# A change to a kernel

A Trainium2 kernel in raw Bass. Each change is traced through the code before it is run; then its result is given, and at the end why.

## The inputs

From the reference program:

~~~python
D_MODEL = 1024
BATCH = 1
SEQ = 1024
DEPTH = 2
N_A = max(1, DEPTH // 2)
N_B = DEPTH - N_A
D_CONV = D_MODEL
CONV_K = 3
N_HEADS = 16
HEAD_DIM = D_MODEL // N_HEADS
D_ATTN = N_HEADS * HEAD_DIM
Q_BLOCK = 128
EPS = 1e-6
DEPTH_2 = 1
N_MIXERS = 2
N_MEM = 256
MIX_WIDTH = D_MODEL
MEM_HEADS = 4
MEM_WIDTH = MIX_WIDTH // 4
MEM_HEAD_DIM = MEM_WIDTH // MEM_HEADS
MAIN_WIDTH = MIX_WIDTH - MEM_WIDTH
MLA_HEADS = 12
QK_NOPE = 64
QK_ROPE = 32
V_HEAD = MAIN_WIDTH // MLA_HEADS
Q_LORA = (3 * D_MODEL) // 8
KV_LORA = D_MODEL // 4
ROPE_THETA = 10000.0
FNET_GROUPS = 4
FNET_GROUP_DIM = MAIN_WIDTH // FNET_GROUPS
MLA_IN = Q_LORA + KV_LORA + QK_ROPE + MEM_WIDTH + MIX_WIDTH
FNET_IN = MAIN_WIDTH + MEM_WIDTH + MIX_WIDTH
_drawn_inputs = setup_inputs
def setup_inputs(seed=0):
    out = dict(first_inputs(seed))
    for name, value in second_inputs(seed + 1).items():
        if name != "x":
            out[name + "_2"] = value
    return out
def setup_inputs(seed=0):
    import zlib
    import numpy as np
    out = dict(_drawn_inputs(seed))
    spreads = {}
    factors = {'a_mod_b': 3.899,
     'a_norm_g': 3.713,
     'kv_mod_b': 8.0,
     'kv_norm_g': 8.0,
     'b_mod_b': 8.0,
     'b_norm_g': 8.0,
     'final_norm_g': 2.879,
     'norm_g_l0_2': 8.0,
     'q_norm_g_l0_2': 8.0,
     'kv_norm_g_l0_2': 8.0,
     'mem_norm_g_l0_2': 8.0,
     'final_norm_g_2': 2.791}
    for name, (base, spread) in spreads.items():
        noise = np.random.default_rng([zlib.crc32(name.encode()), seed]).standard_normal(out[name].shape)
        drawn = base * np.exp(spread * noise) if base else spread * noise
        out[name] = __import__('jax').numpy.asarray(drawn.astype(out[name].dtype))
    for name, factor in factors.items():
        out[name] = (out[name] * factor).astype(out[name].dtype)
    return out
~~~

## The kernel

This version passes the check below. Parts that the changes do not touch are left out, as marked.

~~~python
import math
from contextlib import ExitStack
import numpy as np
import concourse.bass as bass
import concourse.mybir as mybir
F32 = mybir.dt.float32
F32R = mybir.dt.float32r
I32 = mybir.dt.int32
ALU = mybir.AluOpType
ACT = mybir.ActivationFunctionType
AX = mybir.AxisListType
P = 128
D = 1024
KT = D // P
TOK = 1024
HALF = 512
EPS = 1e-6
HEAD = 64
SB_HEADS = 16
MLA_HEADS = 12
ROPE = 32
RH = ROPE // 2
MEM_HEADS = 4
N_MEM = 256
Q_LORA_T = 3
KV_LORA_T = 2
GATE0 = 8
L0_COLS = [0, 128, 256, 384, 512, 640, 672, 800] + [928 + P * j for j in range(8)]
STAGES = [("a_in", 32), ("a_out", 8), ("kv", 16), ("qz", 16), ("b_out", 8), ("l0", 16),
          ("uq", 9), ("ukv", 12), ("mem", 4), ("l0_out", 8)]
FIRST = {}
_n = 0
for _name, _count in STAGES:
    FIRST[_name] = _n
    _n += _count
CHUNKS = _n
COUNT = dict(STAGES)
KTILES = {"uq": Q_LORA_T, "ukv": KV_LORA_T}
VECTORS = [("c", 8), ("a_b", 24), ("kv_b", 16), ("b_b", 24), ("a_g", 8), ("kv_g", 8), ("b_g", 8),
           ("f1_g", 8), ("l0_g", 8), ("q_g", 3), ("ckv_g", 2), ("mem_g", 8), ("f2_g", 8),
           ("conv", 24), ("freq", 1)]
COL = {}
_n = 0
for _name, _count in VECTORS:
    COL[_name] = _n
    _n += _count
NVEC = _n
TWO_PI = 2.0 * math.pi
C1 = 6.28125
C2 = float(np.float32(np.round((TWO_PI - C1) * 2.0 ** 23) / 2.0 ** 23))
C3 = TWO_PI - C1 - C2
MAGIC = 1.5 * 2.0 ** 23
PI_F = float(np.nextafter(np.float32(math.pi), np.float32(0)))
SLOT_W = TOK + 4
LOOP = True
def repeat(eng, first, end, body):
    if LOOP and end - first > 1:
        with eng.Fori(first, end) as i:
            body(i)
    else:
        for i in range(first, end):
            body(i)
def build(nc, wall, vecs, xT, mod_a, mod_rest, pos, memT, out):
    ctx = ExitStack()
    def sb(name, shape, dt=F32):
        return ctx.enter_context(nc.sbuf_tensor(name, shape, dt))
    def sem(name):
        return ctx.enter_context(nc.semaphore(name))
    def dram(name, shape):
        return nc.dram_tensor(name, shape, F32, kind="Internal").ap()
    y_d = dram("y_d", [KT, P, TOK])
    kv_d = dram("kv_d", [2 * D, TOK])
    qz_d = dram("qz_d", [2 * D, TOK])
    o_d = dram("o_d", [D, TOK])
    l0_d = dram("l0_d", [16 * P, TOK])
    q2_d = dram("q2_d", [9 * P, TOK])
    qr_d = dram("qr_d", [2, MLA_HEADS * RH, TOK])
    kr_d = dram("kr_d", [ROPE, TOK])
    kv2_d = dram("kv2_d", [MLA_HEADS * P, TOK])
    mkv_d = dram("mkv_d", [4 * P, N_MEM])
    br_d = dram("br_d", [D, TOK])
    cs_d = dram("cs_d", [2, 6 * RH, TOK])
    with ctx:
        R = sb("R", [P, KT * TOK])
        HH = sb("HH", [P, KT * TOK], F32R)
        HL = sb("HL", [P, KT * TOK], F32R)
        WST = sb("WST", [P, 2, D])
        WH = sb("WH", [P, 2, D], F32R)
        WL = sb("WL", [P, 2, D], F32R)
        ACC = sb("ACC", [P, 6, TOK])
        XS = sb("XS", [P, 3, TOK])
        SC = sb("SC", [P, 4, SLOT_W])
        QH = sb("QH", [P, 2, TOK], F32R)
        QL = sb("QL", [P, 2, TOK], F32R)
        VV = sb("VV", [P, TOK], F32R)
        VS = sb("VS", [P, 2, TOK], F32R)
        IDF = sb("IDF", [P, P])
        IDR = sb("IDR", [P, P], F32R)
        ONE = sb("ONE", [P, P])
        LATER = sb("LATER", [P, P])
        VEC = sb("VEC", [P, NVEC])
        CS = sb("CS", [P, KT])
        MOD = sb("MOD", [P, 64])
        GS = sb("GS", [P, 24])
        SM = sb("SM", [P, 4, 8])
        COLS = sb("COLS", [P, 8, 4])
        PS = ctx.enter_context(nc.psum_tensor("PS", [P, 8, HALF], F32))
# ... lines 108 to 145 left out
        tr_done = sem("tr_done")
        th_done = sem("th_done")
# ... lines 148 to 160 left out
        def rk(k):
            return R[:, bass.ds(k * TOK, TOK)]
        def hk(h, k, n=TOK):
            return h[:, k * TOK:k * TOK + n]
        def two(ap):
            return ap.rearrange("p (a b) -> p a b", a=2)
        def chunk_psum(par, ntok=TOK):
            return PS[:, 2 * par:2 * par + 2, :] if ntok == TOK else PS[:, 2 * par, 0:ntok]
        def like(ap, ntok=TOK):
            return two(ap) if ntok == TOK else ap
        def vcol(name, k=0, n=1):
            return VEC[:, COL[name] + k:COL[name] + k + n]
        def work(s, n=TOK):
            return SC[:, s, 0:n]
        def xs(s, n=TOK, rows=P):
            return XS[0:rows, s, 0:n]
        def tiles(t):
            return t.rearrange("(m p) n -> m p n", p=P)
        def mem_tile(k):
            return ACC[:, 4 + k // 4, (k % 4) * N_MEM:(k % 4 + 1) * N_MEM]
        def wall_at(g):
            return wall[bass.ds(g, 1)].rearrange("a p n -> (a p) n")
        XSN = {}
        at = [0, 0, 0]
        def plan(stage, slots, dmas=None):
            for n, s in enumerate(slots):
                at[s] += 16 * (dmas[n] if dmas else 1)
                XSN[stage, n] = (s, at[s])
# ... lines 189 to 200 left out
        def xs_count(stage, n0, per, i):
            s, c = XSN[stage, n0]
            if (stage, n0 + per) not in XSN:
                return s, c
            return s, c + (XSN[stage, n0 + per][1] - c) * i
# ... lines 206 to 211 left out
        for name, kts in [("a_in", 8), ("kv", 8), ("qz", 8), ("b_out", 8), ("x3", 8), ("l0", 8),
                          ("uq", 3), ("ukv", 2), ("mem", 8), ("l0_out", 8)]:
            T0[name] = tb
            tb += kts
        SQ, STAT, sq = {}, {}, 0
        for n, (name, c) in enumerate([("a_in", 8), ("kv", 8), ("x3", 8), ("l0", 8), ("uq", 3),
                                       ("ukv", 2), ("mem", 8), ("final", 8)]):
            SQ[name], STAT[name] = (sq, c, sq + n), n
            sq += c
        ES0, es = {}, [0, 0]
        for name in ("kv", "qz", "l0", "uq", "ukv", "mem"):
            ES0[name] = tuple(es)
            for m in range(COUNT[name]):
                es[m % 2] += 16
        ES_END = tuple(es)
        G0 = {"b_out": 0, "l0_out": 64}
        TABLE_STEPS = 18
        ROPE_STEPS = 6
        class Pass:
            def __init__(self, name, heads, rows, causal, scale, nk):
                self.name, self.heads, self.rows, self.causal = name, heads, rows, causal
                self.scale, self.nk, self.stacked = scale, nk, rows == HEAD
                self.nkt = [(t + 1 if causal else nk // P) for t in range(8)]
                self.halves = [(n + 3) // 4 for n in self.nkt]
                self.vsteps = (nk // P + 3) // 4
                self.before = [sum(self.halves[:t]) for t in range(8)]
                self.per = sum(self.halves)
        sbk = Pass("sb", SB_HEADS, HEAD, True, 1.0 / math.sqrt(HEAD), TOK)
        mla = Pass("mla", MLA_HEADS, HEAD + ROPE, False, 1.0 / math.sqrt(HEAD + ROPE), TOK)
        mmx = Pass("memory", MEM_HEADS, HEAD, False, 1.0 / math.sqrt(HEAD), N_MEM)
        heads = th = tl = soft = 0
        for a in (sbk, mla, mmx):
            a.head0, a.th0, a.tl0, a.soft0 = heads, th, tl, soft
            heads += a.heads
            th += a.heads * a.per
            tl += a.heads * (a.per + a.vsteps)
            soft += 0 if a.causal else 8 * a.heads
        def th_count(a, h, t, half):
            return a.th0 + h * a.per + a.before[t] + half + 1
        def tl_count(a, h, t, half, last=False):
            n = a.tl0 + h * (a.per + a.vsteps) + a.vsteps + a.before[t] + half + 1
            return n + (a.vsteps if t == 7 and not last else 0)
        def v_count(a, h, step, first=False):
            if first:
                return a.tl0 + step + 1
            return a.tl0 + (h - 1) * (a.per + a.vsteps) + a.vsteps + a.before[7] + step + 1
        def heads_of(eng, a, body):
            body(0, 0, True, False)
            body(1, 1, False, False)
            def pair(i):
                for j in range(2):
                    body(2 * i + j, j, False, False)
            repeat(eng, 1, a.heads // 2 - 1, pair)
            body(a.heads - 2, 0, False, False)
            body(a.heads - 1, 1, False, True)
        def keys_by_queries(H, a, t, half):
            lo, hi = 4 * half, min(a.nkt[t], 4 * half + 4)
            hf, q = t // 4, (t % 4) * P
            v = H[:, 4096 * hf:4096 * hf + 4096].rearrange("p (k q) -> p k q", q=HALF)
            return v[:, lo:hi, q:q + P], hi - lo
        def v_parity(a, step, j, first=False):
            if first:
                return (a.tl0 + step) % 2
            odd = (a.per + a.vsteps) % 2
            return (a.tl0 + odd * (1 - j) + a.vsteps + a.before[7] + step) % 2
        def parity(a, t, half, j=0, last=False):
            odd = (a.per + a.vsteps) % 2
            extra = a.vsteps if t == 7 and not last else 0
            return (a.tl0 + odd * j + a.vsteps + a.before[t] + half + extra) % 2
        block = ctx.enter_context(nc.Block())
        @block.sync
        def _(sp):
            def xs_load(slot, dst, src):
                sp.dma_start(dst, src).then_inc(xs_loaded[slot], 16)
            def load_chunk(g, par):
                sp.wait_ge(w_lo, g - 1)
                sp.dma_start(WST[:, par, :], wall_at(g)).then_inc(w_loaded[par], 16)
            def stream(first, end):
                if (end - first) % 2:
                    load_chunk(first, first % 2)
                    first += 1
                def pair(i):
                    for j in range(2):
                        load_chunk(first + 2 * i + j, (first + j) % 2)
                repeat(sp, 0, (end - first) // 2, pair)
# ... lines 297 to 309 left out
            def a_in(c, first):
                def mod_tile(i):
                    slot, _ = XSN["mod_rest", i]
                    if first and i < 3:
                        sp.wait_ge(tab_stored, 32)
                    else:
                        sp.wait_ge(mod_acc, 16 + 6 * c + i - 2)
                    xs_load(slot, xs(slot),
                            mod_rest[bass.ds(6 * c + i, 1)].rearrange("a p n -> (a p) n"))
                for i in range(4):
                    load_chunk(4 * c + i + 2, i % 2)
                    if i == 1 and not first:
                        sp.wait_ge(y_ready, c)
                        sp.dma_start(y_d[bass.ds(c - 1, 1)].rearrange("a p n -> (a p) n"), work(2))\
# ... lines 324 to 339 left out
            def rows(t, r, n):
                return t[bass.ds(r, n), :]
            def load_head(a, h):
                g = 3 * (a.head0 + h)
                sp.wait_ge(qk_lo, g - 2 if not (isinstance(h, int) and h == 0) else g)
                if a is mla:
                    xs_load(0, XS[0:HEAD, 0, :], rows(q2_d, HEAD * h, HEAD))
# ... lines 347 to 349 left out
                else:
                    for s in range(2):
                        xs_load(0, XS[HEAD * s:HEAD * s + HEAD, 0, :],
                                rows(qz_d, HEAD * h, HEAD) if a is sbk else
                                rows(l0_d, 6 * P + HEAD * h, HEAD))
                sp.wait_ge(qk_lo, g - 1 if not (isinstance(h, int) and h == 0) else g)
                if a is mla:
                    xs_load(1, XS[0:HEAD, 1, :], rows(kv2_d, P * h, HEAD))
# ... lines 358 to 363 left out
                for s in range(2):
# ... lines 365 to 367 left out
                    xs_load(2, XS[HEAD * s:HEAD * s + HEAD, 2, 0:a.nk], src)
            def store_out(a, h, hf, row0, dst):
                sp.wait_ge(oo_done, 2 * (a.head0 + h) + hf + 1)
                sp.dma_start(dst[bass.ds(row0 + HEAD * h, HEAD), hf * HALF:(hf + 1) * HALF],
                             ACC[0:HEAD, 2 + hf, 0:HALF]).then_inc(o_stored[hf], 16)
            def attend(a, dst, row0):
                load_head(a, 0)
                def head(h, j, first, last):
                    if not last:
                        load_head(a, h + 1)
                    if not first:
                        store_out(a, h - 1, 1, row0, dst)
                    store_out(a, h, 0, row0, dst)
                heads_of(sp, a, head)
                store_out(a, a.heads - 1, 1, row0, dst)
            def load_product(stage, name, product, gate0, gate_d, stored):
                for s in range(2):
                    sp.wait_ge(o_stored[s], 16 * stored)
                for k in range(8):
                    if k >= 2:
                        sp.wait_ge(t_ready, T0[name] + k - 1)
                    sp.dma_start(work(k % 2), gate_d[gate0 + k]).then_inc(gate_loaded[k % 2], 16)
                    if k >= 3:
                        sp.wait_ge(h_ready, H0[name] + k - 2)
                    xs_load(k % 3, xs(k % 3), product[k * P:(k + 1) * P, :])
# ... lines 393 to 407 left out
            for b in range(3):
# ... lines 409 to 416 left out
                for s in range(2):
                    sp.wait_ge(rope_seq, ROPE_STEPS * b + 3 * s + 3)
                    dst = kr_d[RH * s:RH * s + RH, :] if b == 2 else \
                        qr_d[s][6 * RH * b:6 * RH * b + n, :]
                    sp.dma_start(dst, SC[0:n, 2 + s, 0:TOK]).then_inc(rope_stored[s], 16)
            for k in range(KV_LORA_T):
                if k == 0:
# ... lines 424 to 449 left out
            def lo_chunk(g, par):
                pool.wait_ge(w_hi, g + 1)
                gp.tensor_tensor(WL[:, par, :], WST[:, par, :], WH[:, par, :].bitcast(F32),
                                 ALU.subtract).then_inc(w_lo, 1)
            def lo_chunks(first, end):
                if (end - first) % 2:
                    lo_chunk(first, first % 2)
                    first += 1
                def pair(i):
                    for j in range(2):
                        lo_chunk(first + 2 * i + j, (first + j) % 2)
                repeat(pool, 0, (end - first) // 2, pair)
# ... lines 462 to 485 left out
            def lo_heads(a):
                lo_head(a, 0, 0)
                heads_of(pool, a, lambda h, j, first, last:
                         None if last else lo_head(a, h + 1, 1 - j))
# ... lines 490 to 498 left out
        def _(act):
            sc = nc.scalar
            def stage(name, bodies, round_next=True):
                g0, n = FIRST[name], COUNT[name]
                def step(body, m, j, half, last):
                    g, par = g0 + m, (g0 + j) % 2
                    if round_next or not last:
                        act.wait_ge(w_loaded[1 - par], 16 * (half + par + 1))
                        act.wait_ge(chunk_done, g)
                        sc.activation(WH[:, 1 - par, :], WST[:, 1 - par, :], ACT.Copy)\
                            .then_inc(w_hi, 1)
                    body(m, j, g, par)
                begin = 0
                for end, body in bodies:
                    def pair(i, last=False):
                        for j in range(2):
                            step(body, 2 * i + j, j, (g0 + j) // 2 + i, last and j == 1)
# ... lines 516 to 526 left out
            def first_chunk(g):
                act.wait_ge(w_loaded[g % 2], 16 * (g // 2 + 1))
                sc.activation(WH[:, g % 2, :], WST[:, g % 2, :], ACT.Copy).then_inc(w_hi, 1)
            def store_chunk(name, dst, func=ACT.Copy, ntok=TOK):
                def body(m, j, g, par):
                    act.wait_ge(chunk_done, g + 1)
                    act.wait_ge(es_stored[j], ES0[name][j] + 8 * (m - j))
                    sc.activation(like(work(j, ntok), ntok), chunk_psum(par, ntok), func)\
                        .then_inc(psum_freed, 1)
                    act.wait_ge(psum_freed, g + 1)
                    act.dma_start(dst[bass.ds(m, 1)].rearrange("a p n -> (a p) n"),
                                  work(j, ntok)).then_inc(es_stored[j], 16)
                return body
            def squares(name, k, src, ntok=TOK):
                act.wait_ge(acc_done, SQ[name][2] + k)
                sc.activation(work(k % 2, ntok), src, ACT.Square).then_inc(sq_done, 1)
            def rstd(name):
                act.wait_ge(stat_dve, 2 * STAT[name] + 2)
                sc.activation(SM[:, 2, :], SM[:, 1, :], ACT.Sqrt).then_inc(stat_act, 1)
            def hi_tiles(name, kts, src, shift=None, ntok=TOK, xs_stage=None, t_wait=True):
                for k in range(kts):
                    if t_wait:
# ... lines 549 to 554 left out
                    if shift is None:
                        sc.activation(hk(HH, k, ntok), src(k), ACT.Copy).then_inc(hi_ready, 1)
                    else:
                        sc.activation(hk(HH, k, ntok), src(k), ACT.Identity, bias=shift(k))\
                            .then_inc(hi_ready, 1)
            act.wait_ge(vec_loaded, 16)
            sc.activation(CS[:], vcol("c", 0, 8), ACT.Silu).then_inc(silu_c, 1)
            for k in range(8):
                act.wait_ge(x_loaded[k], 16)
# ... lines 564 to 567 left out
            for n in range(2):
                act.wait_ge(tab_seq, 2 + 7 * (n + 1))
                sc.activation(XS[0:6 * RH, 1 + n, :], SC[0:6 * RH, 3, 0:TOK], ACT.Sin)\
                    .then_inc(sin_done, 1)
                act.wait_ge(sin_done, n + 1)
                act.dma_start(cs_d[1 - n], XS[0:6 * RH, 1 + n, :]).then_inc(tab_stored, 16)
            def a_in(c):
                for i in range(4):
                    g, par = 4 * c + i, i % 2
                    act.wait_ge(w_loaded[1 - par], 16 * (2 * c + (i + 1) // 2 + 1))
                    act.wait_ge(chunk_done, g)
                    sc.activation(WH[:, 1 - par, :], WST[:, 1 - par, :], ACT.Copy).then_inc(w_hi, 1)
                    if i == 0:
                        act.wait_ge(chunk_done, g + 1)
                        sc.activation(two(work(0)), chunk_psum(par), ACT.Copy)\
                            .then_inc(psum_freed, 1)
                    if i == 3:
                        act.wait_ge(chunk_done, g + 1)
                        act.wait_ge(psum_freed, g)
                        sc.activation(two(work(3)), chunk_psum(par), ACT.Silu)\
                            .then_inc(psum_freed, 1)
            a_in(0)
            repeat(act, 1, 8, a_in)
            hi_tiles("a_out", 8, lambda k: xs(k % 3), xs_stage="y", t_wait=False)
            def out_squares(stat):
                def body(m, j, g, par):
                    act.wait_ge(psum_freed, g + 1)
                    act.wait_ge(acc_done, SQ[stat][2] + m)
                    sc.activation(work(j), rk(m), ACT.Square).then_inc(sq_done, 1)
                return body
            stage("a_out", [(8, out_squares("kv"))])
# ... lines 599 to 602 left out
            stage("qz", [(8, store_chunk("qz", tiles(qz_d))),
                         (16, store_chunk("qz", tiles(qz_d), ACT.Silu))], round_next=False)
            def hi_head(a, h, j, which):
                n = 3 * h + which
                s, c = xs_count(a.name, which, 3, h)
                act.wait_ge(xs_loaded[s], c)
                if which == 2:
                    if not (isinstance(h, int) and h == 0):
                        act.wait_ge(tr_done, v_count(a, h - 1, a.vsteps - 1,
                                                     isinstance(h, int) and h == 1))
                    sc.activation(VV[:, 0:a.nk], xs(2, a.nk), ACT.Copy).then_inc(qk_hi, 1)
                    return
                if not (isinstance(h, int) and h < 2):
                    act.wait_ge(s_done, 8 * (a.head0 + h - 1))
                r = P if a.stacked else a.rows
                if which == 0:
                    sc.activation(QH[0:r, j, :], xs(0, TOK, r), ACT.Copy).then_inc(qk_hi, 1)
                else:
                    sc.activation(WH[0:r, j, 0:a.nk], xs(1, a.nk, r), ACT.Copy).then_inc(qk_hi, 1)
            def scores_in(t, n):
                if n <= HALF:
                    return PS[:, 2 * (t % 2), 0:n]
                return PS[:, 2 * (t % 2):2 * (t % 2) + 2, :].rearrange("p a b -> p (a b)")[:, 0:n]
            def prob(a, h, t):
                u = 8 * (a.head0 + h) + t
                n = a.nkt[t] * P
                if a.causal:
                    act.wait_ge(s_done, u + 1)
                    sc.activation(SC[:, t % 4, 0:n], scores_in(t, n), ACT.Sigmoid, scale=-a.scale)\
                        .then_inc(e_done, 1)
                else:
                    act.wait_ge(nb_done, a.soft0 + 8 * h + t + 1)
                    sc.activation(SC[:, t % 4, 0:n], scores_in(t, n), ACT.Exp, scale=a.scale,
                                  bias=COLS[:, t, 1:2], accum_out=COLS[:, t, 2:3])\
                        .then_inc(e_done, 1)
            def hi_tile(a, h, j, t, last):
                for half in range(a.halves[t]):
                    dst, n = keys_by_queries(HH, a, t, half)
                    act.wait_ge(tr_done, tl_count(a, h, t, half, last))
                    src = PS[:, 4 + parity(a, t, half, j, last), 0:n * P].rearrange("p (k q) -> p k q", q=P)
                    sc.activation(dst, src, ACT.Copy).then_inc(th_done, 1)
            def lower(a, h, hf):
                act.wait_ge(av_done, 2 * (a.head0 + h) + hf + 1)
                act.wait_ge(oo_done, 2 * (a.head0 + h))
                sc.activation(ACC[0:HEAD, hf, 0:HALF], PS[HEAD:P, 6 + hf, :], ACT.Copy)\
                    .then_inc(ob_done, 1)
            def attend(a):
                for w in range(3):
                    hi_head(a, 0, 0, w)
                ahead = 2 if a.causal else 1
                for t in range(ahead):
                    prob(a, 0, t)
                def head(h, j, first, last):
                    for t in range(8):
                        if t + ahead < 8:
                            prob(a, h, t + ahead)
                        elif not last:
                            prob(a, h + 1, t + ahead - 8)
                        if t == 0 and not first:
                            lower(a, h - 1, 0)
                        hi_tile(a, h, j, t, last)
                        if t == 4 and not first:
                            lower(a, h - 1, 1)
                        if t in (1, 2, 3) and not last:
                            hi_head(a, h + 1, 1 - j, t - 1)
                heads_of(act, a, head)
                for hf in range(2):
                    lower(a, a.heads - 1, hf)
            attend(sbk)
            act.wait_ge(chunk_done, FIRST["b_out"])
            first_chunk(FIRST["b_out"])
            hi_tiles("b_out", 8, lambda k: xs(k % 3))
            stage("b_out", [(8, out_squares("x3"))])
            rstd("x3")
            for k in range(8):
                act.wait_ge(t_ready, T0["x3"] + k + 1)
                squares("l0", k, rk(k))
            rstd("l0")
            hi_tiles("l0", 8, lambda k: xs(k % 3))
            stage("l0", [(8, store_chunk("l0", tiles(l0_d))),
                         (16, store_chunk("l0", tiles(l0_d), ACT.Silu))])
            for k in range(Q_LORA_T):
                s, c = XSN["uq", k]
                act.wait_ge(xs_loaded[s], c)
                squares("uq", k, xs(k))
            rstd("uq")
            hi_tiles("uq", Q_LORA_T, lambda k: xs(k))
            stage("uq", [(9, store_chunk("uq", tiles(q2_d)))])
            for k in range(KV_LORA_T):
                s, c = XSN["ukv", k]
                act.wait_ge(xs_loaded[s], c)
                if k == 0:
# ... lines 695 to 705 left out
            hi_tiles("mem", 8, mem_tile, ntok=N_MEM)
            stage("mem", [(4, store_chunk("mem", tiles(mkv_d), ntok=N_MEM))], round_next=False)
            for s in range(2):
                act.wait_ge(es_stored[s], ES_END[s])
# ... lines 710 to 713 left out
            hi_tiles("l0_out", 8, lambda k: xs(k % 3))
            stage("l0_out", [(8, out_squares("final"))], round_next=False)
            rstd("final")
        @block.vector
        def _(dve):
            v = nc.vector
            def sum_clear(name):
                v.memset(work(2), 0.0).then_inc(acc_done, 1)
            def sum_add(name, m, j, ntok=TOK):
                q0, _, a0 = SQ[name]
                dve.wait_ge(sq_done, q0 + m + 1)
                dve.wait_ge(acc_done, a0 + m + 1)
                v.tensor_tensor(work(2, ntok), work(2, ntok), work(j, ntok), ALU.add)\
                    .then_inc(acc_done, 1)
            def stats(name, size, ntok=TOK):
                n, s = ntok // P, STAT[name]
                dve.wait_ge(stat_mm, 2 * s + 1)
                v.tensor_scalar(SM[:, 0, 0:n], PS[:, 4, 0:n], 1.0 / size, EPS, ALU.mult, ALU.add)\
                    .then_inc(stat_dve, 1)
                dve.wait_ge(stat_dve, 2 * s + 1)
                v.reciprocal(SM[:, 1, 0:n], SM[:, 0, 0:n]).then_inc(stat_dve, 1)
                dve.wait_ge(stat_mm, 2 * s + 2)
            def rstd_rows(ntok=TOK):
                return PS[:, 5:7, :] if ntok == TOK else PS[:, 5, 0:ntok]
            def normed(name, kts, src, tmp, gain, shift=None, ntok=TOK):
                def scaled(k):
                    if H0[name] + k >= 3:
                        dve.wait_ge(h_ready, H0[name] + max(0, k - 2))
                    v.scalar_tensor_tensor(out=like(tmp(k), ntok), in0=like(src(k), ntok),
                                           scalar=gain(k), in1=rstd_rows(ntok), op0=ALU.mult,
                                           op1=ALU.mult).then_inc(t_ready, 1)
                for k in range(min(2, kts)):
                    scaled(k)
                for k in range(kts):
                    dve.wait_ge(hi_ready, H0[name] + k + 1)
                    if shift is None:
                        v.tensor_tensor(hk(HL, k, ntok), tmp(k), hk(HH, k, ntok).bitcast(F32),
                                        ALU.subtract).then_inc(h_ready, 1)
                    else:
# ... lines 753 to 757 left out
            def mod_add(n, grp, kt, slot, count, first):
                dve.wait_ge(xs_loaded[slot], count)
                if first:
                    dve.wait_ge(acc_clear, 1 if isinstance(n, int) and n < 16 else 2)
                else:
                    dve.wait_ge(mod_acc, n - (1 if isinstance(n, int) and n < 16 else 5))
                v.scalar_tensor_tensor(out=ACC[:, grp, :], in0=xs(slot), scalar=kt,
                                       in1=ACC[:, grp, :], op0=ALU.mult, op1=ALU.add)\
                    .then_inc(mod_acc, 1)
# ... lines 767 to 818 left out
            def a_in(c, first):
                def mods(i0):
                    for i in range(i0, i0 + 3):
                        slot, _ = XSN["mod_rest", i]
                        count = XSN["mod_rest", i][1] + 32 * c
                        mod_add(16 + 6 * c + i, i, CS[:, bass.ds(c, 1)], slot, count, first)
# ... lines 825 to 843 left out
                v.tensor_tensor(t, t, work(3), ALU.mult).then_inc(y_ready, 1)
            a_in(0, True)
            repeat(dve, 1, 8, lambda c: a_in(c, False))
            dve.wait_ge(mod_mm, 2)
            v.tensor_tensor(MOD[:, 16:64], PS[:, 7, 0:48], vcol("a_b", 16, 48), ALU.add)\
                .then_inc(mod_ready, 1)
            dve.wait_ge(mod_ready, 3)
# ... lines 851 to 854 left out
            def lo_tiles(name, stage):
                for k in range(8):
                    dve.wait_ge(hi_ready, H0[name] + k + 1)
                    v.tensor_tensor(hk(HL, k), xs(k % 3), hk(HH, k).bitcast(F32), ALU.subtract)\
                        .then_inc(h_ready, 1)
            def out_chunks(name, stat, gate):
                g0, n = FIRST[name], COUNT[name]
                def pair(i):
                    for j in range(2):
                        m, par = 2 * i + j, (g0 + j) % 2
                        dve.wait_ge(chunk_done, g0 + m + 1)
                        v.scalar_tensor_tensor(out=two(rk(m)), in0=chunk_psum(par),
                                               scalar=gate(m), in1=two(rk(m)), op0=ALU.mult,
                                               op1=ALU.add).then_inc(psum_freed, 1)
                        sum_add(stat, m, j)
                repeat(dve, 0, n // 2, pair)
# ... lines 871 to 877 left out
            normed("qz", 8, rk, lambda k: xs(k % 3), lambda k: GS[:, 16 + k:17 + k],
                   lambda k: MOD[:, 40 + k:41 + k])
            def row_max(a, h, t):
                u = 8 * (a.head0 + h) + t
                s = a.soft0 + 8 * h + t
                dve.wait_ge(s_done, u + 1)
                src = PS[:, 2 * (t % 2):2 * (t % 2) + 2, :] if a.nk > HALF else \
                    PS[:, 2 * (t % 2), 0:a.nk]
                v.reduce_max(COLS[:, t, 0:1], src, AX.XY if a.nk > HALF else AX.X)\
                    .then_inc(m_done, 1)
                dve.wait_ge(m_done, s + 1)
                v.tensor_scalar(COLS[:, t, 1:2], COLS[:, t, 0:1], -a.scale, None, ALU.mult)\
                    .then_inc(nb_done, 1)
            def probs(a, h, t):
                u = 8 * (a.head0 + h) + t
                n = a.nkt[t] * P
                if a.causal:
                    dve.wait_ge(e_done, u + 1)
                    v.memset(SC[:, t % 4, n:n + 1], 1.0).then_inc(scan_done, 1)
                    s = SC[:, t % 4, 0:n]
                    v.tensor_tensor_scan(s[:, ::-1], s[:, ::-1], ACC[:, 5, TOK - n:][:, ::-1], 1.0,
                                         ALU.mult, ALU.max).then_inc(scan_done, 1)
                    dve.wait_ge(scan_done, 2 * u + 2)
                    v.tensor_tensor(s, SC[:, t % 4, 1:n + 1], s, ALU.subtract).then_inc(p_done, 1)
                else:
                    dve.wait_ge(e_done, u + 1)
                    v.reciprocal(COLS[:, t, 3:4], COLS[:, t, 2:3]).then_inc(rc_done, 1)
                    dve.wait_ge(rc_done, a.soft0 + 8 * h + t + 1)
                    v.tensor_scalar(SC[:, t % 4, 0:n], SC[:, t % 4, 0:n], COLS[:, t, 3:4], None,
                                    ALU.mult).then_inc(p_done, 1)
            def lo_half(a, h, j, t, half, last):
                hi, n = keys_by_queries(HH, a, t, half)
                lo, _ = keys_by_queries(HL, a, t, half)
                dve.wait_ge(th_done, th_count(a, h, t, half))
                src = PS[:, 4 + parity(a, t, half, j, last), 0:n * P].rearrange("p (k q) -> p k q", q=P)
                v.tensor_tensor(lo, src, hi.bitcast(F32), ALU.subtract).then_inc(tl_done, 1)
            def v_tiles(a, h, j, first=False):
                for step in range(a.vsteps):
                    n = min(HALF, a.nk - HALF * step)
                    c = v_count(a, h, step, first)
                    dve.wait_ge(tr_done, c)
                    v.tensor_copy(VS[:, j, HALF * step:HALF * step + n],
                                  PS[:, 4 + v_parity(a, step, j, first), 0:n].bitcast(F32R))\
                        .then_inc(tl_done, 1)
            def output(a, h, hf):
                g = a.head0 + h
                dve.wait_ge(ob_done, 2 * g + hf + 1)
                dve.wait_ge(o_stored[hf], 16 * g)
                v.tensor_tensor(ACC[0:HEAD, 2 + hf, 0:HALF], PS[0:HEAD, 6 + hf, :],
                                ACC[0:HEAD, hf, 0:HALF], ALU.add).then_inc(oo_done, 1)
            def attend(a):
                v_tiles(a, 0, 0, True)
                if a.causal:
                    probs(a, 0, 0)
                else:
                    row_max(a, 0, 0)
                    row_max(a, 0, 1)
                    probs(a, 0, 0)
                def head(h, j, first, last):
                    for t in range(8):
                        nxt = (h, t + 1) if t < 7 else (h + 1, 0)
                        nxt2 = (h, t + 2) if t < 6 else (h + 1, t - 6)
                        if t < 7 or not last:
                            probs(a, *nxt)
                        if t == 7 and not last:
                            v_tiles(a, h + 1, 1 - j)
                        if t == 0 and not first:
                            output(a, h - 1, 0)
                        lo_half(a, h, j, t, 0, last)
                        if not a.causal and (t < 6 or not last):
                            row_max(a, *nxt2)
                        if a.halves[t] == 2:
                            lo_half(a, h, j, t, 1, last)
                        if t == 4 and not first:
                            output(a, h - 1, 1)
                heads_of(dve, a, head)
                for hf in range(2):
                    output(a, a.heads - 1, hf)
            v.memset(ACC[:, 5, 0:TOK - P], 0.0).then_inc(acc_clear, 1)
            v.tensor_copy(ACC[:, 5, TOK - P:], LATER[:]).then_inc(acc_clear, 1)
            dve.wait_ge(acc_clear, 5)
            attend(sbk)
            def products(name, stage):
                def product(k):
                    s, c = XSN[stage, k]
                    dve.wait_ge(xs_loaded[s], c)
                    dve.wait_ge(gate_loaded[k % 2], G0[name] + 16 * (k // 2 + 1))
                    v.tensor_tensor(xs(k % 3), xs(k % 3), work(k % 2), ALU.mult)\
                        .then_inc(t_ready, 1)
                product(0)
                for k in range(8):
                    if k + 1 < 8:
                        product(k + 1)
                    dve.wait_ge(hi_ready, H0[name] + k + 1)
                    v.tensor_tensor(hk(HL, k), xs(k % 3), hk(HH, k).bitcast(F32), ALU.subtract)\
                        .then_inc(h_ready, 1)
            products("b_out", "bo")
            sum_clear("x3")
# ... lines 976 to 1037 left out
        def _(pe):
            t_ = nc.tensor
            def mod_columns(groups, done):
                for grp in range(groups):
                    for f in range(8):
                        last = t_.matmul(PS[:, 7, 8 * grp + f:8 * grp + f + 1],
                                         ACC[:, grp, f * P:(f + 1) * P], ONE[:, 0:1],
                                         start=True, stop=True)
                last.then_inc(mod_mm, 1)
# ... lines 1047 to 1060 left out
            def chunk(name, g, par, first, ntok=TOK):
                kts = KTILES.get(name, KT)
                pe.wait_ge(w_lo, g + 1)
                if not (isinstance(g, int) and g < 2):
                    pe.wait_ge(psum_freed, g - 1)
                for hf in range(1 if ntok < TOK else 2):
                    n = min(ntok, HALF)
                    dst = PS[:, 2 * par + hf, 0:n]
                    for k in range(kts):
                        if first and hf == 0:
                            pe.wait_ge(h_ready, H0[name] + k + 1)
                        w = slice(k * P, (k + 1) * P)
                        h = slice(k * TOK + hf * HALF, k * TOK + hf * HALF + n)
                        for i, (a, b) in enumerate(((WH, HH), (WL, HH), (WH, HL))):
                            last = t_.matmul(dst, a[:, par, w], b[:, h], start=(k == 0 and i == 0),
                                             stop=(k == kts - 1 and i == 2))
                last.then_inc(chunk_done, 1)
            def project(name, ntok=TOK):
                g0, n = FIRST[name], COUNT[name]
                for m in range(2):
                    chunk(name, g0 + m, (g0 + m) % 2, m == 0, ntok)
                def pair(i):
                    for j in range(2):
                        chunk(name, g0 + 2 * i + j, (g0 + j) % 2, False, ntok)
                repeat(pe, 1, n // 2, pair)
                if n % 2:
                    chunk(name, g0 + n - 1, (g0 + n - 1) % 2, False, ntok)
            def scores(a, h, j, t, start=False):
                g = a.head0 + h
                u = 8 * g + t
                if t == 0:
                    pe.wait_ge(qk_lo, 3 * g + 2)
                if not (isinstance(u, int) and u < 2):
                    pe.wait_ge(e_done, u - 1)
                n = a.nkt[t] * P
                q = slice(t * P, (t + 1) * P)
                terms = ((QH, WH), (QH, WL)) if a.stacked else ((QH, WH), (QL, WH), (QH, WL))
                r = P if a.stacked else a.rows
                for b in range((n + HALF - 1) // HALF):
                    w = min(HALF, n - b * HALF)
                    for i, (x, y) in enumerate(terms):
                        last = t_.matmul(PS[:, 2 * (t % 2) + b, 0:w], x[0:r, j, q],
                                         y[0:r, j, b * HALF:b * HALF + w],
                                         start=(i == 0), stop=(i == len(terms) - 1))
                last.then_inc(s_done, 1)
            def bank_free(c):
                if not (isinstance(c, int) and c <= 2):
                    pe.wait_ge(tl_done, c - 2)
            def transpose_v(a, h, j, first=False):
                g = a.head0 + h
                pe.wait_ge(qk_lo, 3 * g + 3)
                for step in range(a.vsteps):
                    bank_free(v_count(a, h, step, first))
                    for k in range(4 * step, min(4 * step + 4, a.nk // P)):
                        last = t_.transpose(
                            PS[:, 4 + v_parity(a, step, j, first),
                               (k % 4) * P:(k % 4 + 1) * P].bitcast(F32R),
                            VV[:, k * P:(k + 1) * P], IDR[:])
                    last.then_inc(tr_done, 1)
            def transpose_p(a, h, j, t, half, last_head):
                g = a.head0 + h
                if half == 0:
                    pe.wait_ge(p_done, 8 * g + t + 1)
                bank_free(tl_count(a, h, t, half, last_head))
                for k in range(4 * half, min(4 * half + 4, a.nkt[t])):
                    last = t_.transpose(PS[:, 4 + parity(a, t, half, j, last_head),
                                           (k % 4) * P:(k % 4 + 1) * P],
                                        SC[:, t % 4, k * P:(k + 1) * P], IDF[:])
                last.then_inc(tr_done, 1)
            def values(a, h, j, hf, part, last_head=False):
                g = a.head0 + h
                n = a.nkt[4 * hf + 3]
                each = (n + 3) // 4
                if part == 0:
                    t, half = 4 * hf + 3, a.halves[4 * hf + 3] - 1
                    pe.wait_ge(tl_done, tl_count(a, h, t, half, last_head))
                    if not (isinstance(h, int) and g == 0):
                        pe.wait_ge(oo_done, 2 * g + hf - 1)
                for k in range(each * part, min(n, each * part + each)):
                    c0 = max(0, k * P - hf * HALF) if a.causal else 0
                    for i, H in enumerate((HH, HL)):
                        base = 4096 * hf + HALF * k
                        last = t_.matmul(PS[:, 6 + hf, c0:HALF], VS[:, j, k * P:(k + 1) * P],
                                         H[:, base + c0:base + HALF], start=(k == 0 and i == 0),
                                         stop=(k == n - 1 and i == 1))
                    if k == n - 1:
                        last.then_inc(av_done, 1)
            def attend(a):
                transpose_v(a, 0, 0, True)
                scores(a, 0, 0, 0)
                scores(a, 0, 0, 1)
                def head(h, j, first, last):
                    for t in range(8):
                        if t == 7 and not last:
                            transpose_v(a, h + 1, 1 - j)
                        transpose_p(a, h, j, t, 0, last)
                        if t < 6:
                            scores(a, h, j, t + 2)
                        elif not last:
                            scores(a, h + 1, 1 - j, t - 6)
                        if a.halves[t] == 2:
                            transpose_p(a, h, j, t, 1, last)
                        if t >= 4:
                            values(a, h, j, 0, t - 4, last)
                        elif not first:
                            values(a, h - 1, 1 - j, 1, t)
                heads_of(pe, a, head)
                for part in range(4):
                    values(a, a.heads - 1, (a.heads - 1) % 2, 1, part, True)
            pe.wait_ge(consts, 4)
            pe.wait_ge(mod_acc, 16)
            mod_columns(2, 1)
            stats("a_in")
            project("a_in")
            pe.wait_ge(mod_acc, 16 + 48)
            mod_columns(6, 2)
            project("a_out")
            stats("kv")
            project("kv")
            project("qz")
            pe.wait_ge(consts_r, 1)
            pe.wait_ge(psum_freed, FIRST["b_out"])
            attend(sbk)
            project("b_out")
            stats("x3")
            stats("l0")
            project("l0")
# ... lines 1188 to 1198 left out
def kernel(**inputs):
# ... lines 1200 to 1202 left out
    def chunks(w, cols):
        kt = w.shape[0] // P
        t = np.stack([w[:, c:c + P] for c in cols]).reshape(len(cols), kt, P, P)
        t = t.transpose(0, 2, 1, 3).reshape(len(cols), P, kt * P)
        full = np.zeros((len(cols), P, D), w.dtype)
        full[:, :, :kt * P] = t
        return full
# ... lines 1210 to 1219 left out
    def columns(vec):
        return vec.reshape(-1, P).T
    freq = (1.0 / (np.float32(10000.0) ** (np.arange(0, ROPE, 2, dtype=np.float32) / np.float32(ROPE))))
    vecs = np.concatenate([
# ... lines 1224 to 1228 left out
        np.tile(freq.astype(np.float32), P // RH)[:, None]], axis=1)
# ... lines 1230 to 1239 left out
    arrays = {k: np.ascontiguousarray(v) for k, v in arrays.items()}
    nc = bacc.Bacc("TRN2", target_bir_lowering=False, num_devices=1)
    args = [nc.dram_tensor(k, v.shape, mybir.dt.from_np(v.dtype), kind="ExternalInput").ap()
            for k, v in arrays.items()]
    out = nc.dram_tensor("out", (KT, P, TOK), F32, kind="ExternalOutput").ap()
# ... lines 1245 to 1249 left out
~~~

## The check

Each version is built for the chip and then run in the instruction-level simulator with its race detector on. The run must end, and the outputs must be finite and agree with the reference within bounds. A version can fail by a data race, a semaphore race, a deadlock, NaN or inf, wrong values, a read of memory that it has not written, or a refusal by the build. The simulator fills memory that was never written with NaN and refuses most reads of bytes that still belong to an earlier tile.

## Change 1, to the kernel above

~~~diff
--- before.py
+++ after.py
@@ -236,6 +236,9 @@
                 self.vsteps = (nk // P + 3) // 4
                 self.before = [sum(self.halves[:t]) for t in range(8)]
                 self.per = sum(self.halves)
+                self.s_ahead = 3
+                self.e_ahead = 3 if causal else 2
+                self.p_ahead = 2 if causal else 1
         sbk = Pass("sb", SB_HEADS, HEAD, True, 1.0 / math.sqrt(HEAD), TOK)
         mla = Pass("mla", MLA_HEADS, HEAD + ROPE, False, 1.0 / math.sqrt(HEAD + ROPE), TOK)
         mmx = Pass("memory", MEM_HEADS, HEAD, False, 1.0 / math.sqrt(HEAD), N_MEM)
@@ -635,12 +638,12 @@
                     sc.activation(SC[:, t % 4, 0:n], scores_in(t, n), ACT.Exp, scale=a.scale,
                                   bias=COLS[:, t, 1:2], accum_out=COLS[:, t, 2:3])\
                         .then_inc(e_done, 1)
-            def hi_tile(a, h, j, t, last):
-                for half in range(a.halves[t]):
-                    dst, n = keys_by_queries(HH, a, t, half)
-                    act.wait_ge(tr_done, tl_count(a, h, t, half, last))
-                    src = PS[:, 4 + parity(a, t, half, j, last), 0:n * P].rearrange("p (k q) -> p k q", q=P)
-                    sc.activation(dst, src, ACT.Copy).then_inc(th_done, 1)
+            def hi_tile(a, h, j, t, half, last):
+                dst, n = keys_by_queries(HH, a, t, half)
+                act.wait_ge(tr_done, tl_count(a, h, t, half, last))
+                src = PS[:, 4 + parity(a, t, half, j, last), 0:n * P]
+                sc.activation(dst, src.rearrange("p (k q) -> p k q", q=P), ACT.Copy)\
+                    .then_inc(th_done, 1)
             def lower(a, h, hf):
                 act.wait_ge(av_done, 2 * (a.head0 + h) + hf + 1)
                 act.wait_ge(oo_done, 2 * (a.head0 + h))
@@ -649,22 +652,23 @@
             def attend(a):
                 for w in range(3):
                     hi_head(a, 0, 0, w)
-                ahead = 2 if a.causal else 1
-                for t in range(ahead):
+                for t in range(a.e_ahead):
                     prob(a, 0, t)
                 def head(h, j, first, last):
                     for t in range(8):
-                        if t + ahead < 8:
-                            prob(a, h, t + ahead)
-                        elif not last:
-                            prob(a, h + 1, t + ahead - 8)
                         if t == 0 and not first:
                             lower(a, h - 1, 0)
-                        hi_tile(a, h, j, t, last)
+                        nxt = (h, t + a.e_ahead) if t + a.e_ahead < 8 else \
+                            (h + 1, t + a.e_ahead - 8)
+                        hi_tile(a, h, j, t, 0, last)
+                        if t + a.e_ahead < 8 or not last:
+                            prob(a, *nxt)
+                        if a.halves[t] == 2:
+                            hi_tile(a, h, j, t, 1, last)
                         if t == 4 and not first:
                             lower(a, h - 1, 1)
-                        if t in (1, 2, 3) and not last:
-                            hi_head(a, h + 1, 1 - j, t - 1)
+                        if t in (2, 3, 4) and not last:
+                            hi_head(a, h + 1, 1 - j, t - 2)
                 heads_of(act, a, head)
                 for hf in range(2):
                     lower(a, a.heads - 1, hf)
@@ -927,25 +931,26 @@
                                 ACC[0:HEAD, hf, 0:HALF], ALU.add).then_inc(oo_done, 1)
             def attend(a):
                 v_tiles(a, 0, 0, True)
-                if a.causal:
-                    probs(a, 0, 0)
-                else:
-                    row_max(a, 0, 0)
-                    row_max(a, 0, 1)
-                    probs(a, 0, 0)
+                if not a.causal:
+                    for t in range(a.s_ahead):
+                        row_max(a, 0, t)
+                for t in range(a.p_ahead):
+                    probs(a, 0, t)
                 def head(h, j, first, last):
+                    def ahead(t, n):
+                        return (h, t + n) if t + n < 8 else (h + 1, t + n - 8)
                     for t in range(8):
-                        nxt = (h, t + 1) if t < 7 else (h + 1, 0)
-                        nxt2 = (h, t + 2) if t < 6 else (h + 1, t - 6)
-                        if t < 7 or not last:
-                            probs(a, *nxt)
                         if t == 7 and not last:
                             v_tiles(a, h + 1, 1 - j)
                         if t == 0 and not first:
                             output(a, h - 1, 0)
+                        if a.causal and (t + a.p_ahead < 8 or not last):
+                            probs(a, *ahead(t, a.p_ahead))
                         lo_half(a, h, j, t, 0, last)
-                        if not a.causal and (t < 6 or not last):
-                            row_max(a, *nxt2)
+                        if not a.causal and (t + a.p_ahead < 8 or not last):
+                            probs(a, *ahead(t, a.p_ahead))
+                        if not a.causal and (t + a.s_ahead < 8 or not last):
+                            row_max(a, *ahead(t, a.s_ahead))
                         if a.halves[t] == 2:
                             lo_half(a, h, j, t, 1, last)
                         if t == 4 and not first:
@@ -1147,17 +1152,17 @@
                         last.then_inc(av_done, 1)
             def attend(a):
                 transpose_v(a, 0, 0, True)
-                scores(a, 0, 0, 0)
-                scores(a, 0, 0, 1)
+                for t in range(a.s_ahead):
+                    scores(a, 0, 0, t)
                 def head(h, j, first, last):
                     for t in range(8):
                         if t == 7 and not last:
                             transpose_v(a, h + 1, 1 - j)
                         transpose_p(a, h, j, t, 0, last)
-                        if t < 6:
-                            scores(a, h, j, t + 2)
+                        if t + a.s_ahead < 8:
+                            scores(a, h, j, t + a.s_ahead)
                         elif not last:
-                            scores(a, h + 1, 1 - j, t - 6)
+                            scores(a, h + 1, 1 - j, t + a.s_ahead - 8)
                         if a.halves[t] == 2:
                             transpose_p(a, h, j, t, 1, last)
                         if t >= 4:
~~~

### Trace

1. The hunks, in the diff's order.
 - `Pass` gains `s_ahead` 3, `e_ahead` 3 or 2, and `p_ahead` 2 or 1 (causal or not).
 - ACT `hi_tile` handles one half per call: HH, banks 4/5, `tr_done`, `th_done`.
 - ACT `attend`: `prob` runs `e_ahead` ahead and sits after `hi_tile` half 0. `lower(.,0)` goes first. `hi_head` moves to t = 2, 3, 4. Touches SC slots t%4, `e_done`, QH/WH/VV.
 - DVE `attend`: the prologue has three `row_max` (softmax) and `p_ahead` `probs`. `v_tiles` and `output` precede `probs`. Touches SC, COLS, `p_done`, `nb_done`, `tl_done`.
 - PE `attend`: `scores` runs 3 ahead. Touches banks 0-3, `s_done`, and a wait on `e_done`.

2. Does a third score tile overwrite a live one in the two bank pairs? `scores` writes `PS[:, 2 * (t % 2) + b` after `pe.wait_ge(e_done, u - 1)`, so probabilities 0 to u-2 are finished. For u=2 the wait is 1: prob 0 has read banks 0-1. For u=3 it is 2. For u=8 (head 1, t=0, issued at t=5) it is 7, which means prob 6. In the softmax passes prob u-2 itself waited for `nb_done`, so `row_max` u-2 has also read the pair. The wait is inside `scores`, so distance 3 is covered.

3. Is an SC slot rewritten too early? Causal prob(t+3) writes the slot of t-1. It now follows `hi_tile(a, h, j, t, 0, last)`, whose `act.wait_ge(tr_done, tl_count(...))` needs the transpose of (t,0). The PE issued that after every transpose of t-1, and the Trainium skill's tensor engine page has matmuls completing in program order. At t=0 of head 1, prob(h,3) takes slot 3, last used by t=7 of head 0, and tr(0,0) lies beyond both its halves. At t=7, prob(h+1,2) takes slot 2, read by t=6, and tr(7,0) is beyond that. Softmax prob(t+2) takes the slot of t-2, also covered.

4. Prologue slots. Causal prob 2 writes slot 2 behind `s_done` 3. The old code wrote it on that same wait, before any `hi_tile`. The mla prologue now also takes slot 1. `act.wait_ge(es_stored[s], ES_END[s])` closes the earlier DMA stores, and `nb_done` from the DVE puts its earlier SC work before the prob. The rope lines are partly left out.

5. Can the causal prologue lock? PE: scores 0, 1, then 2, waiting for `e_done` 1. ACT: probs 0, 1, 2, and prob 0 needs only `s_done` 1. DVE: `v_tiles`, probs 0, probs 1 (`e_done` 2). At t=0, PE transposes 0 on `p_done` 1, then scores 3 needs `e_done` 2. ACT runs hi 0, then prob 3. DVE runs probs 2 on `e_done` 3, then lo 0. Each wait points to work already issued on the other queue.

6. Middle trip, t=5, causal.
 - PE: tr(5,0) needs probs 5 (DVE, t=3) and its bank two transposes back, (4,0). Scores(h+1,0) needs prob 6 (ACT, t=3) and `qk_lo` 3g+2, fed by `hi_head` which 0 and 1 at ACT t=2, 3. Then tr(5,1).
 - ACT: hi(5,0), prob(h+1,0) on those scores, hi(5,1).
 - DVE: probs 7 (exp issued at ACT t=4), lo(5,0), lo(5,1).
 
 ACT's prob between the halves waits only on scores that precede tr(5,1) on the PE, so no cycle forms.

7. Does `v_tiles` before `probs` and `lo_half` at t=7 jam? PE reaches `transpose_v` after t=6: tr(6,0) used probs 6 from DVE t=4, scores(h+1,1) used prob 7 from ACT t=4, and tr(6,1) freed its bank by lo(5,1). `bank_free` of V step 0 needs lo(6,0) and step 1 needs lo(6,1), both in DVE trip 6. `qk_lo` 3g+3 comes from `hi_head` which 2 at ACT t=4. Then tr(7,0) needs V step 0 copied and probs 7 (DVE t=5). ACT's prob(h+1,2) needs scores after tr(7,0), and those need `e_done` for (h+1,0), given at ACT t=5. This trip drains.

8. Softmax, where DVE feeds ACT. Prologue: row_max 0, 1, 2; row_max 2 needs scores 2, which needs prob 0, which needs `nb_done` from row_max 0, already issued. Trip t=0: PE tr(0,0) on probs 0, scores 3 on prob 1, tr(0,1); ACT hi(0,0), prob 2 on row_max 2, hi(0,1); DVE lo(0,0), probs 1, row_max 3 on scores 3, lo(0,1). Trip t=1: scores 4 needs prob 2 (ACT t=0) and prob 3 needs row_max 3 (DVE t=0). At t=7 without a next head, all three advances are skipped: t+1, t+2 and t+3 are each 8 or more. The `memory` pass has halves 1 and vsteps 1; its transposes at c need lo two tiles back, in an earlier trip.

9. Are COLS entries overwritten? row_max(h+1,0) comes at t=5 and writes `COLS[:, 0, 0:2]`. The DVE had waited for `e_done` of (h,0) before probs(h,0), so ACT's bias read is over. prob(h+1,0), writing column 2, waits for `nb_done`, raised after the DVE's reciprocal of (h,0). The reciprocal's read-after-write on column 3 keeps `rc_done`, and the count stays sequential because probs are still called in tile order.

10. Are the operand buffers safe with earlier next-head scores? `hi_head` for h+1 waits for `s_done` 8·(head0+h), all scores of head h-1, the last users of half 1-j. VV waits for `tr_done` of head h's V transposes, at PE t=7 of head h-1. The body of `lo_head` and parts of `load_head` are left out; their calls did not change.

11. HH and outputs: hi(h,0) overwrites what values(h-1,0,.) read, and tr(h,0,0) is behind those matmuls on the PE. `lower(h-1,0)` first at t=0 waits for `av_done` from PE t=7 of head h-1 (t=5 in the `memory` pass) and `oo_done` from DVE t=4 of h-1. Its DVE partner `output` comes before probs(h,2), which PE needs only at t=2. SP's store of (h,0) then releases load h+2, needed at ACT t=2 of h+1. The counts hold.

12. Counters: `th_done`, `tl_done` and `tr_done` keep their order (V steps, then (7,0), (7,1)), so bank parities match. `scan_done` 2u+2 stays in sequence. Access shapes and operands are those of the old calls, and the `ahead` helper yields in-range t.

13. Nothing found fails. The riskiest new access is causal prob(t+3) writing SC slot (t-1)%4, closed by the `tr_done` wait in `hi_tile` half 0 immediately ahead of it. The remaining doubt lies in the omitted parts of `lo_head` and `load_head`. The forecast is a pass.

Verdict before the run: it passes the check (chance of passing: 90 in 100).

### Result

The version passed the check.

## Why change 1 passed

A near version deadlocked:

~~~text
DeadlockException: Deadlock detected!
simulate(): machine quiescent with 58 timeline(s) still parked — deadlock:
  core 0 I-1061: parked on SemWait { wait: SyncWait { sync_type: semaphore, id: 129, ant_name: Some("qk_hi"), wait_mode: sem_ge_imm, wait_value: Some(52), wait_reg: None }, receive_overhead_ns: 35 }
  core 0 I-2673: parked on SemWait { wait: SyncWait { sync_type: semaphore, id: 133, ant_name: Some("nb_done"), wait_mode: sem_ge_imm, wait_value: Some(3), wait_reg: None }, receive_overhead_ns: 8 }
[cut]
~~~

From that version to this one (the hunks that bear on the fault; 2 others are left out):

~~~diff
--- before.py
+++ after.py
@@ -54,5 +54,4 @@
 SLOT_W = TOK + 4
 LOOP = True
-ORDER = {True: (False, '0p1', (1, 2, 3), 3, 2), False: (True, 'p01', (1, 2, 3), 2, 1)}
 def repeat(eng, first, end, body):
     if LOOP and end - first > 1:
@@ -238,7 +237,7 @@
                 self.before = [sum(self.halves[:t]) for t in range(8)]
                 self.per = sum(self.halves)
-                self.s_ahead = ORDER[causal][3]
-                self.p_ahead = ORDER[causal][4]
-                self.order = ORDER[causal]
+                self.s_ahead = 3
+                self.e_ahead = 3 if causal else 2
+                self.p_ahead = 2 if causal else 1
         sbk = Pass("sb", SB_HEADS, HEAD, True, 1.0 / math.sqrt(HEAD), TOK)
         mla = Pass("mla", MLA_HEADS, HEAD + ROPE, False, 1.0 / math.sqrt(HEAD + ROPE), TOK)
@@ -660,19 +659,15 @@
                         if t == 0 and not first:
                             lower(a, h - 1, 0)
-                        nxt = (h, t + a.s_ahead) if t + a.s_ahead < 8 else \
-                            (h + 1, t + a.s_ahead - 8)
-                        for step in a.order[1]:
-                            if step == "p" and (t + a.s_ahead < 8 or not last):
-                                prob(a, *nxt)
-                            if step == "0":
-                                hi_tile(a, h, j, t, 0, last)
-                            if step == "1" and a.halves[t] == 2:
-                                hi_tile(a, h, j, t, 1, last)
+                        nxt = (h, t + a.e_ahead) if t + a.e_ahead < 8 else \
+                            (h + 1, t + a.e_ahead - 8)
+                        hi_tile(a, h, j, t, 0, last)
+                        if t + a.e_ahead < 8 or not last:
+                            prob(a, *nxt)
+                        if a.halves[t] == 2:
+                            hi_tile(a, h, j, t, 1, last)
                         if t == 4 and not first:
                             lower(a, h - 1, 1)
-                        if t in a.order[2] and not last:
-                            for w in range(3):
-                                if a.order[2][w] == t:
-                                    hi_head(a, h + 1, 1 - j, w)
+                        if t in (2, 3, 4) and not last:
+                            hi_head(a, h + 1, 1 - j, t - 2)
                 heads_of(act, a, head)
                 for hf in range(2):
~~~

The easiest place to break is the first softmax trip, where DVE must feed ACT `nb_done` while ACT must feed DVE `th_done`. Now `row_max` 0, 1 and 2 run in the DVE prologue (`self.s_ahead = 3`), and ACT calls `hi_tile(a, h, j, t, 0, last)` before `prob(a, *nxt)`. By the code, either of these seems enough to break the cycle below (not run).

The near version used `(True, 'p01', (1, 2, 3), 2, 1)` for these passes. DVE made only `row_max` 0 and 1 beforehand. In trip 0, ACT put `prob` 2 first, which waits for `nb_done` 0+0+2+1 = 3. DVE reached `lo_half` of tile 0 first, and that waits for `th_done` from the `hi_tile` queued behind `prob` 2. `row_max` 2 stood after that `lo_half` (as the trip's own `row_max` call does in this version; the near version's own DVE hunk is not printed, so its order there is inferred), so neither queue could move.

The message prints `nb_done` 3, which fits mla's first head because `soft0` is 0 after the causal pass. Its `qk_hi` 52 is 3·17+1, the first operand of mla head 1; likely this is the Pool's `lo_head`, since ACT issues that `hi_head` only in trip 1. The rule comes from the code's waits on in-order queues, and the message agrees.

On a chip. No chip run of this version is shown, and a pass in the simulator leaves that open.

The trace in hindsight. Step 8 decided it: it puts `row_max` 2 in the prologue, `hi(0,0)` before `prob` 2, and `row_max` 3 on scores that need only prologue `prob` 1. Two slips do no harm. Step 6 says "exp issued at ACT t=4", but the causal `prob` is `ACT.Sigmoid`. Step 8 says of the `memory` pass that transposes "need lo two tiles back"; the V step sits between tiles 6 and 7, so tile 7 needs lo of tile 6, and the next head's tile 0 needs the V copy. Both still fall in an earlier trip. Step 10 rested on left-out parts of `lo_head` and `load_head`, and step 4 on partly left-out rope lines. The pass settles those doubts in the simulator only.

To carry over. When a change alters how far tiles run ahead across engines that feed each other in both directions, walk the prologue and first trip of each pass kind: of two engines that wait on each other, at least one's wait must be met by work not queued behind the other's wait.
